# A change to a kernel

A Trainium2 kernel in Tile. Each change is traced through the code before it is run; then its result is given, and at the end why.

## The inputs

From the reference program:

~~~python
D_MODEL = 1024
BATCH = 1
SEQ = 2048
DEPTH = 1
N_MEM = 256
GRID_W = 64
HEAD_DIM = 128
D_MIX = 2 * D_MODEL
A_WIDTH = D_MIX // 2
A_HEADS = A_WIDTH // HEAD_DIM
A_KV_HEADS = A_HEADS // 4
A_GROUP = A_HEADS // A_KV_HEADS
A_KV_WIDTH = A_KV_HEADS * HEAD_DIM
Q_BLOCK = 128
ROPE_AXIS_DIM = HEAD_DIM // 2
ROPE_THETA = 10000.0
B_WIDTH = D_MIX // 4
B_HEADS = B_WIDTH // HEAD_DIM
B_QKV_WIDTH = 3 * B_WIDTH
N_DIR = 2
CONV_K = 5
CHUNK = 64
M_WIDTH = D_MIX // 4
M_HEADS = M_WIDTH // HEAD_DIM
IN_WIDTHS = (A_WIDTH, A_KV_WIDTH, A_KV_WIDTH, B_QKV_WIDTH, N_DIR * B_HEADS, N_DIR * B_HEADS, M_WIDTH, D_MIX)
IN_WIDTH = A_WIDTH + 2 * A_KV_WIDTH + B_QKV_WIDTH + 2 * N_DIR * B_HEADS + M_WIDTH + D_MIX
EPS = 1e-6
kernel_name = "hybrid_parallel_axialgqa_gdeltanet_memxattn"
_drawn_inputs = setup_inputs
def setup_inputs(seed: int = 0) -> dict:
    key = jax.random.key(seed)
    ks = jax.random.split(key, 16)
    f32 = jnp.float32
    nrm = lambda k, shp: jax.random.normal(k, shp, f32)
    dt = jnp.exp(jax.random.uniform(ks[8], (DEPTH, N_DIR, B_HEADS), f32, np.log(1e-3), np.log(1e-1)))
    return {
        "x": nrm(ks[0], (BATCH, SEQ, D_MODEL)),
        "mem": nrm(ks[1], (BATCH, N_MEM, D_MODEL)),
        "norm_pre_w": 1.0 + 0.02 * nrm(ks[2], (DEPTH, D_MODEL)),
        "w_in": nrm(ks[3], (DEPTH, D_MODEL, IN_WIDTH)) * D_MODEL ** -0.5,
        "q_norm_w": 1.0 + 0.02 * nrm(ks[4], (DEPTH, HEAD_DIM)),
        "k_norm_w": 1.0 + 0.02 * nrm(ks[5], (DEPTH, HEAD_DIM)),
        "conv_w": nrm(ks[6], (DEPTH, CONV_K, B_QKV_WIDTH)) * CONV_K ** -0.5,
        "a_log": jnp.log(jax.random.uniform(ks[7], (DEPTH, N_DIR, B_HEADS), f32, 1.0, 16.0)),
        "dt_bias": dt + jnp.log(-jnp.expm1(-dt)),
        "delta_norm_w": 1.0 + 0.02 * nrm(ks[9], (DEPTH, HEAD_DIM)),
        "mem_norm_w": 1.0 + 0.02 * nrm(ks[10], (DEPTH, D_MODEL)),
        "w_mem_kv": nrm(ks[11], (DEPTH, D_MODEL, 2 * M_WIDTH)) * D_MODEL ** -0.5,
        "w_out": nrm(ks[12], (DEPTH, D_MIX, D_MODEL)) * D_MIX ** -0.5,
        "norm_post_w": 1.0 + 0.02 * nrm(ks[13], (DEPTH, D_MODEL)),
    }
def setup_inputs(seed=0):
    import zlib
    import numpy as np
    out = dict(_drawn_inputs(seed))
    spreads = {}
    factors = {'q_norm_w': 8.0,
     'k_norm_w': 8.0,
     'delta_norm_w': 3.708,
     'mem_norm_w': 8.0,
     'norm_post_w': 3.878}
    for name, (base, spread) in spreads.items():
        noise = np.random.default_rng([zlib.crc32(name.encode()), seed]).standard_normal(out[name].shape)
        drawn = base * np.exp(spread * noise) if base else spread * noise
        out[name] = __import__('jax').numpy.asarray(drawn.astype(out[name].dtype))
    for name, factor in factors.items():
        out[name] = (out[name] * factor).astype(out[name].dtype)
    return out
~~~

## The kernel

This version passes the check below. Parts that the changes do not touch are left out, as marked.

~~~python
import math
from contextlib import ExitStack
import numpy as np
import concourse.bass as bass
import concourse.tile as tile
from concourse import mybir
from concourse._compat import with_exitstack
from concourse.masks import make_identity
# ... lines 9 to 14 stand in the diff
AX = mybir.AxisListType
PSUM = bass.MemoryType.PSUM
DRAM = bass.MemoryType.DRAM
S = 2048
D = 1024
NMEM = 256
EPS = 1e-6
SCALE = 128.0 ** -0.5
# ... lines 23 to 28 stand in the diff
    nc = tc.nc
    class Engine:
        def __init__(self, engine):
            self.engine, self.pinned = engine, False
        def __getattr__(self, name):
# ... lines 34 to 40 left out
    V, G, A, T = (Engine(e) for e in (nc.vector, nc.gpsimd, nc.scalar, nc.tensor))
# ... lines 42 to 44 left out
    def dma(to, of):
        if to.dtype == F32R:
            to, of = to.bitcast(F32), of.bitcast(F32)
        nc.sync.dma_start(to, of)
    def wdma(to, of):
        if to.dtype == F32R:
            to, of = to.bitcast(F32), of.bitcast(F32)
        nc.gpsimd.dma_start(to, of)
    const = ctx.enter_context(tc.tile_pool(name="const", bufs=1))
# ... lines 54 to 65 stand in the diff
    NI_d = scratch("NI", [2, 2, TB, 128, 2, 2, 128])
    FT_d = scratch("FT", [4, 2, 2, TB, 4, 32, 32])
    O_d = [scratch(f"Od{i}", [2, TB, 128, 2, 128]) for i in range(2)]
    ident = const.tile([128, 128], F32, name="ident")
    make_identity(nc, ident)
    identb = const.tile([128, 128], BF16, name="identb")
    V.tensor_copy(identb, ident)
    ones = const.tile([128, 128], F32, name="ones")
    V.memset(ones, 1.0)
    tri = const.tile([128, 2, 128], F32, name="tri")
    dma(tri, t["tri"])
    convw = const.tile([128, 12, 5], F32, name="convw")
    for k in range(5):
        dma(convw[:, :, k], t["conv_w"][0, k].rearrange("(c p) -> p c", p=128))
    V.tensor_scalar(convw, convw, 0.5, None, op0=ALU.mult)
    wd = const.tile([128, 1], F32, name="wd")
    dma(wd, t["delta_norm_w"].rearrange("o d -> d o"))
    V.tensor_scalar(wd, wd, 0.5, None, op0=ALU.mult)
    alog = const.tile([128, 8], F32, name="alog")
    dma(alog, t["a_log"].rearrange("o a b -> o (a b)").to_broadcast([128, 8]))
    dtb = const.tile([128, 8], F32, name="dtb")
# ... lines 87 to 92 stand in the diff
        V.tensor_scalar(x, ss, scale, eps, op0=ALU.mult, op1=ALU.add)
        V.tensor_scalar(y.bitcast(I32), x.bitcast(I32), -0.5, 1597463007.0, op0=ALU.mult, op1=ALU.add)
        for i in range(3):
            V.scalar_tensor_tensor(u, y, -0.5, y, op0=ALU.mult, op1=ALU.mult)
            V.tensor_tensor(u, u, x, op=ALU.mult)
            V.scalar_tensor_tensor(y, u, 1.5, y, op0=ALU.add, op1=ALU.mult)
        if post is not None:
            V.tensor_scalar(y, y, post, None, op0=ALU.mult)
    def load_w(pool, src, n, raw_shape, eng_lo, raws=2):
        raw = pool.tile(raw_shape, F32, tag="wraw", name="wraw", bufs=raws)
        for ap_to, ap_from in src(raw):
            wdma(ap_to, ap_from)
        hi = pool.tile(raw_shape, F32R, tag="whl", name="whi", bufs=n)
        lo = pool.tile(raw_shape, F32R, tag="whl", name="wlo", bufs=n)
        A.copy(hi, raw)
# ... lines 108 to 114 stand in the diff
    def tp_ps(name, shape=(128, 512)):
        return ps1.tile(list(shape), F32, tag="tp", name=name, bufs=4)
    hT = []
    def split_evac(ps, hi, lo, scale=None):
        if scale is None:
            A.copy(hi, ps)
            V.tensor_tensor(lo, ps, hi.bitcast(F32), op=ALU.subtract)
# ... lines 122 to 127 stand in the diff
            for wt, ht in ((hi[:, kc], 0), (hi[:, kc], 1), (lo[:, kc], 0)):
                T.matmul(ps, wt, hT[tb4][ht][:, kc, :], start=(n == 0), stop=(n == 3 * KC - 1))
                n += 1
                if n < 3 * KC:
                    yield
    w12 = ExitStack()
    wpool = w12.enter_context(tc.tile_pool(name="w12", bufs=1))
    def load_group(segs):
        width = sum(n for _, n in segs)
        res = []
        for half in range(2):
            def src(raw):
# ... lines 140 to 143 left out
            hi, lo = load_w(wpool, src, 6, [128, 4, width], G)
            res.append((hi, lo))
        return res
    def tok_proj(ps, wg, tb):
        hh, hl = hT[tb // 4]
        sl = slice((tb % 4) * 128, (tb % 4) * 128 + 128)
        n = 0
        for kc in range(KC):
            hi, lo = wg[kc // 4]
# ... lines 153 to 155 left out
    with tc.tile_pool(name="s0", bufs=1) as p:
# ... lines 157 to 172 left out
        mTt = hpool.tile([128, 2, KC, NMEM], F32R, tag="B16", name="mT", bufs=8)
# ... lines 174 to 183 left out
        for j in range(2):
            sl = slice(j * 128, j * 128 + 128)
            turned(scaled(xs[j], wmem, rst[:, j:j + 1], f"m{j}"), mT[0][:, :, sl], mT[1][:, :, sl], f"m{j}")
        dma(wpre, t["norm_pre_w"].to_broadcast([128, D]))
        def mem_group(g):
            wg = []
            for half in range(2):
                def src(raw):
# ... lines 192 to 194 left out
            for u in range(2):
                sl = slice(u * 128, u * 128 + 128)
                n = 0
                for kc in range(KC):
                    hi, lo = wg[kc // 4]
                    k = kc % 4
                    for i, (m_, w_) in enumerate(((0, hi), (1, hi), (0, lo))):
                        st, sp = (n == 0), (n == 3 * KC - 1)
                        if g < 2:
                            T.matmul(ps[:, u, :], w_[:, k, sl], mT[m_][:, kc, :], start=st, stop=sp)
# ... lines 205 to 218 stand in the diff
        wav = load_group([(1280, 256), (3072, 16)])
        hs = {}
        def tok_norm(tb):
            ss = p.tile([128, 2], F32, tag="ss", name=f"ss{tb}", bufs=2)
            rst = p.tile([128, 2], F32, tag="rst", name=f"rst{tb}", bufs=2)
            xs = []
            for j in range(2):
                xt = p.tile([128, D], F32, tag="x", name=f"x{tb + j}", bufs=3)
                dma(xt, t["x"][0, (tb + j) * 128:(tb + j + 1) * 128, :])
                row_stats(xt, ss[:, j:j + 1], f"x{tb + j}")
                xs.append(xt)
            rsqrt(p, rst, ss, [128, 2], 1.0 / D, EPS)
            for j in range(2):
                hs[tb + j] = scaled(xs[j], wpre, rst[:, j:j + 1], f"{tb + j}")
        def tok_turn(tb):
            sl = slice((tb % 4) * 128, (tb % 4) * 128 + 128)
            turned(hs.pop(tb), hT[tb // 4][0][:, :, sl], hT[tb // 4][1][:, :, sl], f"{tb}")
        def av_proj(tb):
# ... lines 237 to 254 stand in the diff
            sq = p.tile([128, 4, 2, 128], F32, tag="sq", name=f"sq{nm}")
            ss = p.tile([128, 8], F32, tag="ss", name=f"ss{nm}", bufs=2)
            rst = p.tile([128, 8], F32, tag="rst", name=f"rst{nm}", bufs=2)
            A.activation(sq, qr, AF.Square)
            V.tensor_reduce(ss, sq.rearrange("p a h d -> p (a h) d"), axis=AX.X, op=ALU.add)
            t1 = p.tile([128, 4, 2, 128], F32, tag="sq", name=f"t1{nm}")
            t2 = p.tile([128, 4, 2, 128], F32, tag="t2", name=f"t2{nm}")
            cb = ct[:, 4 * b:4 * b + 4, :].unsqueeze(2).to_broadcast([128, 4, 2, 128])
            for h in range(2):
# ... lines 264 to 266 left out
                for s_ in range(2):
                    G.tensor_tensor(t5[:, :, :, s_, :], q5[:, :, :, 1 - s_, :], s5[:, :, :, s_, :], op=ALU.mult)
            V.tensor_tensor(t1, qr, cb, op=ALU.mult)
            rsqrt(p, rst, ss, [128, 8], 1.0 / 128, EPS, post)
            V.tensor_tensor(t1, t1, t2, op=ALU.add)
            V.tensor_tensor(qr, t1, rst.rearrange("p (a h) -> p a h", h=2).unsqueeze(3).to_broadcast([128, 4, 2, 128]), op=ALU.mult)
        def qk_turn(nm, b, qr, which, g):
            for h in range(2):
# ... lines 275 to 287 stand in the diff
            st = p.tile([128, TB, 128], F32, tag="st", name=f"st{which}")
            wb = p.tile([128, 2, 128], F32, tag="wb", name=f"wb{which}")
            dma(ct, t["cos"].rearrange("(b p) d -> p b d", p=128))
            dma(st, t["sin"].rearrange("(b p) d -> p b d", p=128))
            dma(wb[:, 0, :], nw.to_broadcast([128, 128]))
            nv = nw.rearrange("o (a s d) -> o a s d", a=2, s=2)
            wv = wb[:, 1, :].rearrange("p (a s d) -> p a s d", a=2, s=2)
            for s_ in range(2):
                dma(wv[:, :, s_, :], nv[:, :, 1 - s_, :].to_broadcast([128, 2, 32]))
# ... lines 297 to 316 left out
    with tc.tile_pool(name="s2", bufs=1) as p:
# ... lines 318 to 341 left out
            th = p.tile([128, 512], F32, tag="th", name=f"th{ch}_{b}", bufs=2)
# ... lines 343 to 345 left out
        def b_turn(ch, b):
            kind, hd = ch // 4, ch % 4
            hp, hh = hd // 2, hd % 2
# ... lines 349 to 360 left out
            pt = tp_ps(f"bt{ch}_{b}", (128, 4, 128))
# ... lines 362 to 377 left out
        def b_back(ch, b):
            if (ch, b) not in kts_:
                return
            kt = kts_.pop((ch, b))
            hp, hh = (ch % 4) // 2, ch % 2
            pt = tp_ps(f"bu{ch}_{b}", (128, 4, 128))
            for j in range(4):
                T.transpose(pt[:, j, :], kt[:, j, :], ident)
# ... lines 386 to 393 stand in the diff
    w12.close()
# ... lines 395 to 408 stand in the diff
            A.activation(th, ps, AF.Tanh, scale=0.5)
            go = zp.tile([128, 512], F32, tag="go", name=f"zg{ct}_{b}", bufs=2)
            V.scalar_tensor_tensor(go, th, 1.0, ps, op0=ALU.add, op1=ALU.mult)
            wdma(gate_d[ct, :, b * 512:(b + 1) * 512], go)
            yield
    def mq_units(h):
        hi, lo = load_cols(3088 + 128 * h)
        for b in range(4):
            ps = mm_ps(f"mq{h}_{b}")
            yield from chan_proj(ps, hi, lo, b)
            mh = zp.tile([128, 512], F32R, tag="th", name=f"mqh{h}_{b}", bufs=2)
            ml = zp.tile([128, 512], F32R, tag="go", name=f"mql{h}_{b}", bufs=2)
            split_evac(ps, mh, ml, SCALE)
            wdma(mqT_d[0][h, :, b * 512:(b + 1) * 512], mh)
            wdma(mqT_d[1][h, :, b * 512:(b + 1) * 512], ml)
            yield
    def all_units():
        for ct in range(8, 12):
# ... lines 427 to 434 stand in the diff
            next(fill_units, None)
    pin(T)
    fill(FILL[0])
    def bulk(name):
        return bp.tile([128, 2, 4, TB], F32, tag=name, name=name)
    maskb = bp.tile([128, 2, 2, 128], BF16, name="maskb")
    for d in range(2):
        for h in range(2):
            V.tensor_scalar(maskb[:, d, h, :], tri[:, d, :], BIG, -BIG, op0=ALU.mult, op1=ALU.add)
    gg, ngc, gam, ngam, tail, egl, beta = (bulk(n) for n in ("gg", "ngc", "gam", "ngam", "tail", "egl", "beta"))
    with tc.tile_pool(name="s3g", bufs=1) as p:
# ... lines 446 to 453 left out
        V.tensor_tensor(ax, ax, xa, op=ALU.min)
        A.activation(u, ax, AF.Exp)
        V.tensor_scalar(s_, u, 2.0, None, op0=ALU.add)
        V.reciprocal(s_, s_)
        V.tensor_tensor(s_, s_, u, op=ALU.mult)
        V.tensor_tensor(s2, s_, s_, op=ALU.mult)
# ... lines 460 to 463 left out
        V.tensor_tensor(acc, acc, s_, op=ALU.mult)
        V.scalar_tensor_tensor(acc, xa, 0.0, acc, op0=ALU.max, op1=ALU.add)
# ... lines 466 to 475 left out
        V.tensor_tensor(ax, ax, bx, op=ALU.min)
        A.activation(u, ax, AF.Exp)
        V.tensor_scalar(u, u, 1.0, None, op0=ALU.add)
        V.reciprocal(u, u)
        V.tensor_scalar(ax, bx, 0.0, None, op0=ALU.min)
        A.activation(s_, ax, AF.Exp)
        V.tensor_tensor(beta, u, s_, op=ALU.mult)
# ... lines 483 to 496 left out
    with tc.tile_pool(name="s3a", bufs=1) as p:
# ... lines 498 to 548 left out
    with tc.tile_pool(name="s3b", bufs=1) as p:
# ... lines 550 to 680 left out
        def finish(hp, oss):
            rs = p.tile([128, 2, TB], F32, tag="ors", name=f"ors{hp}")
            hs = slice(2 * hp, 2 * hp + 2)
# ... lines 684 to 686 left out
            for c in range(0, TB, 2):
                oi = p.tile([128, 2, 2, 128], F32, tag="fi", name=f"fi{hp}_{c}")
                ga = p.tile([128, 2, 256], F32, tag="ga", name=f"ga{hp}_{c}")
# ... lines 690 to 695 left out
                pt = tp_ps(f"ot{hp}_{c}", (128, 2, 256))
# ... lines 697 to 702 left out
        done = iter(())
        for hp in range(2):
# ... lines 705 to 707 left out
            for _ in range(4):
                next(inv)
                fill(FILL[6])
            for s in range(TB):
                inv1 = inverse(hp, s + 1) if s + 1 < TB else iter(())
                next(inv1, None)
                step(hp, s, St, oss, inv, inv1, lambda: next(done, None))
                inv = inv1
            done = finish(hp, oss)
# ... lines 717 to 889 stand in the diff
            rsqrt(p, rs, ss, [128, 1], 1.0 / D, EPS)
# ... lines 891 to 918 stand in the diff
_INS = ["x", "mem", "norm_pre_w", "w_in", "q_norm_w", "k_norm_w", "conv_w", "a_log", "dt_bias",
        "delta_norm_w", "mem_norm_w", "w_mem_kv", "w_out", "norm_post_w"]
def _tables():
    inv = np.float32(10000.0) ** (-np.arange(0, 64, 2, dtype=np.float32) / np.float32(64))
    tok = np.arange(S)
    row = (tok // 64).astype(np.float32)[:, None] * inv.astype(np.float32)
    col = (tok % 64).astype(np.float32)[:, None] * inv.astype(np.float32)
    cos = np.concatenate([np.cos(row), np.cos(row), np.cos(col), np.cos(col)], axis=1).astype(np.float32)
    sin = np.concatenate([-np.sin(row), np.sin(row), -np.sin(col), np.sin(col)], axis=1).astype(np.float32)
# ... lines 928 to 943 left out
~~~

## The check

Each version is built for the chip and then run in the instruction-level simulator with its race detector on. The run must end, and the outputs must be finite and agree with the reference within bounds. A version can fail by a data race, a semaphore race, a deadlock, NaN or inf, wrong values, a read of memory that it has not written, or a refusal by the build. The simulator fills memory that was never written with NaN and refuses most reads of bytes that still belong to an earlier tile. Tile gives a tile its slot at its first write; tiles of one tag take their slots in the order in which the code first writes them, while other ready work may be reordered; a deadlock over slots is found when the kernel is built. The race detector takes semaphore waits and drains, with what follows from them, as order. Queue order serves between TensorE's matmuls and transposes, except in the row-tile case below; on another engine it does not order a compute instruction's write after an earlier compute instruction's read, whatever the distance. It also counts as data races, when nothing orders them, two engines on one PSUM bank and 32-partition quadrant, reads included; two matmuls from different row tiles of one tiling mode into one bank and quadrant; and two Pool instructions in which different Q7 cores both read or both write the same 16 partitions, the cores being counted from each operand's start partition. A wait on an engine's compute instruction covers its earlier compute instructions. Most reads of SBUF or PSUM bytes last written under another tensor's name are refused, padding included.

## Change 1, to the kernel above

~~~diff
--- before.py
+++ after.py
@@ -9,6 +9,7 @@
 F32 = mybir.dt.float32
 F32R = mybir.dt.float32r
 BF16 = mybir.dt.bfloat16
+F16 = mybir.dt.float16
 I32 = mybir.dt.int32
 AF = mybir.ActivationFunctionType
 ALU = mybir.AluOpType
@@ -23,6 +24,7 @@
 TB = S // 128
 KC = D // 128
 BIG = 1e30
+QW = 256
 FILL = (72, 2, 300, 6, 8, 4, 12)
 @with_exitstack
 def hybrid_layer(ctx: ExitStack, tc: tile.TileContext, t: dict, out, dbg=None):
@@ -54,12 +56,13 @@
     dr = ctx.enter_context(tc.tile_pool(name="dr", bufs=1, space=DRAM))
     def scratch(name, shape, dt=F32):
         return dr.tile(shape, dt, name=name)
-    qT_d = [scratch(f"qT{i}", [8, 128, S], F32R) for i in range(2)]
-    kT_d = [scratch(f"kT{i}", [2, 128, S], F32R) for i in range(2)]
-    v_d = [scratch(f"v{i}", [S, 256], F32R) for i in range(2)]
+    qT_d = scratch("qT", [8, 128, 2, S], F32R)
+    kT_d = scratch("kT", [2, 128, 2, S], F32R)
+    v_d = scratch("v", [TB, 128, 256])
+    v16_d = scratch("v16", [128, 2, TB, 256], F16)
     mqT_d = [scratch(f"mqT{i}", [4, 128, S], F32R) for i in range(2)]
     mkT_d = [scratch(f"mkT{i}", [128, 4, NMEM], F32R) for i in range(2)]
-    mv_d = [scratch(f"mv{i}", [128, 2, 512], F32R) for i in range(2)]
+    mv16_d = scratch("mv16", [128, 2, 2, 512], F16)
     gate_d = scratch("gate", [16, 128, S])
     mix_d = scratch("mix", [16, 128, S])
     bx_d = scratch("bx", [2, TB, 128, 4, 2, 128])
@@ -87,6 +90,9 @@
     dma(dtb, t["dt_bias"].rearrange("o a b -> o (a b)").to_broadcast([128, 8]))
     ab = const.tile([128, TB, 16], F32, name="ab")
     ssq = const.tile([128, 4, TB], F32, name="ssq")
+    vmax = const.tile([128, TB], F32, name="vmax")
+    mvmax = const.tile([128, 2], F32, name="mvmax")
+    vs, vcs, mvs, mvcs = (const.tile([128, 1], F32, name=n) for n in ("vs", "vcs", "mvs", "mvcs"))
     def rsqrt(pool, y, ss, shape, scale, eps, post=None):
         x = pool.tile(shape, F32, tag="rs_x", name="rs_x")
         u = pool.tile(shape, F32, tag="rs_u", name="rs_u")
@@ -108,7 +114,7 @@
         eng_lo.tensor_tensor(lo, raw, hi.bitcast(F32), op=ALU.subtract)
         return hi, lo
     p1 = ExitStack()
-    hpool = p1.enter_context(tc.tile_pool(name="hT", bufs=1))
+    hpool = ctx.enter_context(tc.tile_pool(name="hT", bufs=1))
     ps1 = p1.enter_context(tc.tile_pool(name="ps1", bufs=1, space=PSUM))
     def mm_ps(name, shape=(128, 512)):
         return ps1.tile(list(shape), F32, tag="mm", name=name, bufs=4)
@@ -122,6 +128,19 @@
         else:
             A.activation(hi, ps, AF.Copy, scale=scale)
             V.scalar_tensor_tensor(lo, ps, scale, hi.bitcast(F32), op0=ALU.mult, op1=ALU.subtract)
+    def pow2_scale(mx, s, cs, name):
+        m = const.tile([128, 2], F32, tag="p2m", name=f"p2m{name}")
+        e = const.tile([128, 1], I32, tag="p2e", name=f"p2e{name}")
+        V.tensor_reduce(m[:, 0:1], mx, axis=AX.X, op=ALU.max)
+        ps = tp_ps(f"p2{name}", (128, 130))
+        T.transpose(ps[0:1, 0:128], m[:, 0:1], ident)
+        V.tensor_reduce(m[0:1, 1:2], ps[0:1, 0:128], axis=AX.X, op=ALU.max)
+        V.tensor_scalar(m[0:1, 1:2], m[0:1, 1:2], 2.0 ** -90, None, op0=ALU.max)
+        T.matmul(ps[:, 129:130], ones[0:1, :], m[0:1, 1:2], start=True, stop=True)
+        V.tensor_copy(m[:, 0:1], ps[:, 129:130])
+        V.tensor_scalar(e, m[:, 0:1].bitcast(I32), 0x7f800000, None, op0=ALU.bitwise_and)
+        V.tensor_scalar(s.bitcast(I32), e, -1.0, float(268 << 23), op0=ALU.mult, op1=ALU.add)
+        V.tensor_scalar(cs.bitcast(I32), e, 1.0, -float(30 << 23), op0=ALU.mult, op1=ALU.add)
     def chan_proj(ps, hi, lo, tb4):
         n = 0
         for kc in range(KC):
@@ -205,14 +224,16 @@
                         else:
                             T.matmul(ps[:, u, :], mT[m_][:, kc, sl], w_[:, k, :], start=st, stop=sp)
                         n += 1
+            if g >= 2:
+                A.copy(mvt[:, :, (g - 2) * 256:(g - 1) * 256], ps)
+                V.tensor_reduce(mvmax[:, g - 2:g - 1], ps, axis=AX.XY, op=ALU.max, apply_absolute_value=True)
+                return
             hi = p.tile([128, 2, 256], F32R, tag="mo", name=f"moh{g}", bufs=1)
             lo = p.tile([128, 2, 256], F32R, tag="mo2", name=f"mol{g}", bufs=1)
             split_evac(ps, hi, lo)
             for i, x_ in enumerate((hi, lo)):
-                if g < 2:
-                    dma(mkT_d[i][:, 2 * g:2 * g + 2, :], x_)
-                else:
-                    dma(mv_d[i][:, :, (g - 2) * 256:(g - 1) * 256], x_)
+                dma(mkT_d[i][:, 2 * g:2 * g + 2, :], x_)
+        mvt = p.tile([128, 2, 512], F32, tag="mvt", name="mvt")
         for g in range(4):
             mem_group(g)
         hT.extend([hpool.tile([128, KC, 512], F32R, tag="B16", name=f"hT{i}_{b}", bufs=8) for i in range(2)] for b in range(4))
@@ -237,18 +258,26 @@
             ps = mm_ps(f"av{tb}")
             tok_proj(ps[:, 0:272], wav, tb)
             A.copy(ab[:, tb, :], ps[:, 256:272])
-            vh = p.tile([128, 256], F32R, tag="vh", name=f"vh{tb}", bufs=2)
-            vl = p.tile([128, 256], F32R, tag="vl", name=f"vl{tb}", bufs=2)
-            split_evac(ps[:, 0:256], vh, vl)
-            dma(v_d[0][tb * 128:(tb + 1) * 128, :], vh)
-            dma(v_d[1][tb * 128:(tb + 1) * 128, :], vl)
+            vt = p.tile([128, 256], F32, tag="vt", name=f"vt{tb}", bufs=2)
+            A.copy(vt, ps[:, 0:256])
+            V.tensor_reduce(vmax[:, tb:tb + 1], ps[:, 0:256], axis=AX.X, op=ALU.max, apply_absolute_value=True)
+            dma(v_d[tb], vt)
+        def mem_values():
+            pow2_scale(mvmax, mvs, mvcs, "mv")
+            mv16 = p.tile([128, 2, 2, 512], F16, tag="h", name="mv16", bufs=3)
+            A.activation(mv16[:, 0], mvt, AF.Copy, scale=mvs)
+            V.scalar_tensor_tensor(mv16[:, 1], mvt, mvs, mv16[:, 0], op0=ALU.mult, op1=ALU.subtract)
+            dma(mv16_d, mv16)
         for i in range(TB + 4):
+            if i == 6:
+                mem_values()
             if i < TB and i % 2 == 0:
                 tok_norm(i)
             if 0 <= i - 2 < TB:
                 tok_turn(i - 2)
             if 0 <= i - 4 < TB:
                 av_proj(i - 4)
+    pow2_scale(vmax, vs, vcs, "v")
     with tc.tile_pool(name="s1", bufs=1) as p:
         pending = []
         def rotate(nm, b, qr, ct, st, post):
@@ -275,13 +304,11 @@
                 pt = tp_ps(f"qt{nm}_{h}", (128, 4, 128))
                 for j in range(4):
                     T.transpose(pt[:, j, :], qr[:, j, h, :], ident)
-                hi = p.tile([128, 4, 128], F32R, tag="qhi", name=f"qhi{nm}_{h}", bufs=2)
-                lo = p.tile([128, 4, 128], F32R, tag="qlo", name=f"qlo{nm}_{h}", bufs=2)
-                split_evac(pt, hi, lo)
+                qo = p.tile([128, 2, 4, 128], F32R, tag="qo", name=f"qo{nm}_{h}", bufs=2)
+                split_evac(pt, qo[:, 0], qo[:, 1])
                 dst = (kT_d if which == 0 else qT_d)
                 hh = h if which == 0 else 2 * g + h
-                for i, x_ in enumerate((hi, lo)):
-                    dma(dst[i][hh, :, b * 512:(b + 1) * 512], x_.rearrange("p a b -> p (a b)"))
+                dma(dst[hh, :, :, b * 512:(b + 1) * 512], qo.rearrange("p i a b -> p i (a b)"))
         for which in range(2):
             nw = t["k_norm_w"] if which == 0 else t["q_norm_w"]
             ct = p.tile([128, TB, 128], F32, tag="ct", name=f"ct{which}")
@@ -386,8 +413,22 @@
             ku = p.tile([128, 4, 128], F32, tag="ku", name=f"ku{ch}_{b}")
             A.copy(ku, pt)
             dma(bx(hp, b, 0, hh), ku)
+        v32s, v16s = {}, {}
+        def v_split(tb, k):
+            if k == 0:
+                v32s[tb] = p.tile([128, 256], F32, tag="v32", name=f"v32_{tb}")
+                dma(v32s[tb], v_d[tb])
+                v16s[tb] = p.tile([128, 2, 256], F16, tag="v16", name=f"v16_{tb}")
+            elif k == 1:
+                A.activation(v16s[tb][:, 0], v32s[tb], AF.Copy, scale=vs)
+            else:
+                v = v16s.pop(tb)
+                V.scalar_tensor_tensor(v[:, 1], v32s.pop(tb), vs, v[:, 0], op0=ALU.mult, op1=ALU.subtract)
+                dma(v16_d[:, :, tb, :], v)
         slots = [(ch, b) for ch in range(12) for b in range(4)]
         for n in range(len(slots) + 6):
+            if n < 3 * TB:
+                v_split(n // 3, n % 3)
             for lag, f in ((0, b_proj), (2, b_conv), (4, b_turn), (6, b_back)):
                 if 0 <= n - lag < len(slots):
                     f(*slots[n - lag])
@@ -395,14 +436,17 @@
     p3 = ExitStack()
     wp = p3.enter_context(tc.tile_pool(name="w3", bufs=1))
     zp = p3.enter_context(tc.tile_pool(name="zp", bufs=1))
-    bp = p3.enter_context(tc.tile_pool(name="bp", bufs=1))
+    p4 = ExitStack()
+    bp = p4.enter_context(tc.tile_pool(name="bp", bufs=1))
     def load_cols(c0):
         def src(raw):
             yield raw, t["w_in"][0, :, c0:c0 + 128].rearrange("(k p) c -> p k c", p=128)
         return load_w(wp, src, 4, [128, KC, 128], G, 1)
-    def z_units(ct):
-        hi, lo = load_cols(3600 + 128 * ct)
-        for b in range(4):
+    def z_units(ct, bs=range(4), w={}):
+        if bs[0] == 0:
+            w[ct] = load_cols(3600 + 128 * ct)
+        hi, lo = w[ct]
+        for b in bs:
             ps = mm_ps(f"z{ct}_{b}")
             yield from chan_proj(ps, hi, lo, b)
             th = zp.tile([128, 512], F32, tag="th", name=f"zt{ct}_{b}", bufs=2)
@@ -427,8 +471,34 @@
             yield from z_units(ct)
         for h in range(4):
             yield from mq_units(h)
-        for ct in list(range(8)) + list(range(12, 16)):
+        for ct in list(range(8)) + [12, 13]:
             yield from z_units(ct)
+        for ct, bs in ((14, (0, 1)), (15, (0, 1))):
+            yield from z_units(ct, bs)
+        attention_loads()
+        for ct, bs in ((14, (2,)), (15, (2,)), (14, (3,)), (15, (3,))):
+            yield from z_units(ct, bs)
+    def slot(name, shape, dt=F32R):
+        return hpool.tile(shape, dt, tag="B16", name=name, bufs=8)
+    at = {}
+    def attention_loads():
+        kts = [slot("K0", [128, 2, S])]
+        at["q0"] = load_q("a0_0", 0, 0)
+        for k in range(4):
+            dma(kts[0][:, :, k * 512:(k + 1) * 512], kT_d[0, :, :, k * 512:(k + 1) * 512])
+        mt = slot("M", [128, 2, 2, 4, NMEM])
+        kts.append(slot("K1", [128, 2, S]))
+        at["PT"] = [slot(f"PT{i}", [128, 2, 2, 16, 128], F16) for i in range(3)]
+        at["v"] = slot("V", [128, 2, TB, 256], F16)
+        dma(at["v"], v16_d)
+        for i in range(2):
+            dma(mt[:, i, 0], mkT_d[i])
+        dma(kts[1], kT_d[1])
+        at["k"], at["m"] = kts, mt
+    def load_q(nm, h, q0):
+        q = zp.tile([128, 2, QW], F32R, tag="th", name=f"q{nm}", bufs=2)
+        dma(q, qT_d[h, :, :, q0:q0 + QW])
+        return q
     fill_units = all_units()
     def fill(n):
         for _ in range(n):
@@ -717,173 +787,235 @@
         for _ in done:
             fill(FILL[6])
     fill(2000)
-    p3.close()
+    p4.close()
     p1.close()
     pin(T, A, V)
-    with ExitStack() as es:
-        p = es.enter_context(tc.tile_pool(name="at", bufs=1))
-        ps2 = es.enter_context(tc.tile_pool(name="ps2", bufs=1, space=PSUM))
-        QW = 256
-        class Block:
-            def __init__(self, u, qb):
-                self.u, self.qb, self.ns = u, qb, u["ns"]
-                self.nm, self.w = f"{u['nm']}_{qb}", 512 // self.ns
-                self.banks = []
-            def score(self, k):
-                u, ns, nm = self.u, self.ns, self.nm
+    ps2 = ctx.enter_context(tc.tile_pool(name="ps2", bufs=1, space=PSUM))
+    p5 = ExitStack()
+    p = p5.enter_context(tc.tile_pool(name="at", bufs=1))
+    kts, vt, mt, PT = at["k"], at["v"], at["m"], at["PT"]
+    mv = wp.tile([128, 2, 2, 512], F16, tag="whl", name="mv16", bufs=4)
+    dma(mv, mv16_d)
+    DVE_KEYS = 1536
+    def pair_ps(name):
+        return ps2.tile([128, 2, 512], F32, tag="s", name=name, bufs=3)
+    class Block:
+        def __init__(self, u, qb):
+            self.u, self.qb, self.nm = u, qb, f"{u['nm']}_{qb}"
+            self.halves = []
+        def score(self, k, j):
+            u, nm = self.u, self.nm
+            if j == 0:
+                self.halves.append(pair_ps(f"s{nm}_{k}"))
+            ps = self.halves[k]
+            parts = ((0, 0), (0, 1), (1, 0))
+            if u["mem"]:
+                for g in range(2):
+                    for n, (a, b) in enumerate(parts):
+                        T.matmul(ps[:, j, g * 256:(g + 1) * 256], mt[:, a, 1, 2 * j + g, k * 128:(k + 1) * 128], mt[:, b, 0, 2 * j + g, :],
+                                 start=(n == 0), stop=(n == 2))
+            else:
+                o = (2 * k + j) * 512
+                for n, (a, b) in enumerate(parts):
+                    T.matmul(ps[:, j, :], u["q"][:, a, self.qb * 128:(self.qb + 1) * 128], u["k"][:, b, o:o + 512], start=(n == 0), stop=(n == 2))
+        def top(self, k):
+            ps = self.halves[k]
+            if self.u["mem"]:
                 if k == 0:
-                    self.mx = p.tile([128, 4, ns], F32, tag=f"mx{ns}", name=f"mx{nm}", bufs=3)
-                    if ns == 1:
-                        self.nmx = p.tile([128, 1], F32, tag="nmx", name=f"nmx{nm}", bufs=3)
-                ps = ps2.tile([128, ns, self.w], F32, tag="s", name=f"s{nm}_{k}", bufs=5)
-                for g in range(ns):
-                    for n, (a, b) in enumerate(((0, 0), (0, 1), (1, 0))):
-                        T.matmul(ps[:, g], u["q"](a, self.qb, k, g), u["k"](b, k, g), start=(n == 0), stop=(n == 2))
-                V.tensor_reduce(self.mx[:, k], ps, axis=AX.X, op=ALU.max, negate=(ns > 1))
-                self.banks.append(ps)
-                if k == 3 and ns == 1:
-                    V.tensor_reduce(self.nmx, self.mx[:, :, 0], axis=AX.X, op=ALU.max, negate=True)
-            def expo(self, k):
-                ns, nm = self.ns, self.nm
+                    self.mx = p.tile([128, 2, 4], F32, tag="mxm", name=f"mx{self.nm}", bufs=2)
+                V.tensor_reduce(self.mx[:, k], ps.rearrange("p a (g c) -> p (a g) c", g=2), axis=AX.X, op=ALU.max, negate=True)
+                return
+            if k == 0:
+                self.mx = p.tile([128, 3], F32, tag="mx", name=f"mx{self.nm}", bufs=3)
+            V.tensor_reduce(self.mx[:, k:k + 1], ps.rearrange("p a c -> p (a c)"), axis=AX.X, op=ALU.max)
+            if k == 1:
+                V.tensor_reduce(self.mx[:, 2:3], self.mx[:, 0:2], axis=AX.X, op=ALU.max, negate=True)
+        def expo(self, k):
+            if k == 0:
+                self.P = p.tile([128, 2, 1024], F32, tag="P", name=f"P{self.nm}", bufs=3)
+            ps = self.halves[k]
+            if self.u["mem"]:
                 if k == 0:
-                    self.sm = p.tile([128, 4, ns], F32, tag=f"sm{ns}", name=f"sm{nm}", bufs=3)
-                    self.P = p.tile([128, 4, ns, self.w], F32, tag="P", name=f"P{nm}", bufs=3)
-                for g in range(ns):
-                    A.activation(self.P[:, k, g], self.banks[k][:, g], AF.Exp, bias=self.nmx if ns == 1 else self.mx[:, k, g:g + 1],
-                                 accum_out=self.sm[:, k, g:g + 1])
-                if k == 3:
-                    if ns == 1:
-                        self.rv = p.tile([128, 1], F32, tag="rv", name=f"rv{nm}", bufs=3)
-                        V.tensor_reduce(self.rv, self.sm[:, :, 0], axis=AX.X, op=ALU.add)
-                        V.reciprocal(self.rv, self.rv)
-                    else:
-                        V.reciprocal(self.sm, self.sm)
-            def scale(self, k):
-                ns = self.ns
-                r = self.rv.to_broadcast([128, self.w]).unsqueeze(1) if ns == 1 else self.sm[:, k].unsqueeze(2).to_broadcast([128, ns, self.w])
-                G.tensor_tensor(self.P[:, k], self.P[:, k], r, op=ALU.mult)
-            def turn(self, k):
-                u, nm = self.u, self.nm
-                if k == 0 and self.qb == 0:
-                    u["PT"] = [p.tile([128, 16 // self.ns, QW], F32R, tag=f"PT{i}{self.ns}", name=f"PT{i}{u['nm']}", bufs=3 - self.ns) for i in range(2)]
-                P = self.P[:, k].rearrange("p g w -> p (g w)")
-                pt = ps2.tile([128, 4, 128], F32, tag="tp", name=f"pt{nm}_{k}", bufs=2)
-                for j in range(4):
-                    T.transpose(pt[:, j, :], P[:, j * 128:(j + 1) * 128], ident)
-                kb, qb = (k, self.qb) if self.ns == 1 else (k % 2, k // 2)
-                dst = [u["PT"][i][:, 4 * kb:4 * kb + 4, qb * 128:(qb + 1) * 128] for i in range(2)]
-                A.copy(dst[0], pt)
-                V.tensor_tensor(dst[1], pt, dst[0].bitcast(F32), op=ALU.subtract)
-        def value(u):
-            q0 = u["q0"]
-            for ct, kbs, val in u["out"]:
-                nm = f"{u['nm']}_{ct}"
-                ga = p.tile([128, QW], F32, tag="ga", name=f"ga{nm}", bufs=2)
-                dma(ga, gate_d[ct, :, q0:q0 + QW])
-                po = ps2.tile([128, 512], F32, tag="pv", name=f"pv{nm}")
-                n, last = 0, 3 * len(kbs) - 1
-                for i, kb in enumerate(kbs):
-                    for vi, pi in ((0, 0), (0, 1), (1, 0)):
-                        T.matmul(po[:, 0:QW], val(vi, i), u["PT"][pi][:, kb, :], start=(n == 0), stop=(n == last))
-                        n += 1
-                    if i == len(kbs) - 1:
-                        ot = p.tile([128, QW], F32, tag="ot", name=f"ot{nm}", bufs=2)
-                        V.scalar_tensor_tensor(ot, po[:, 0:QW], 0.5, ga, op0=ALU.mult, op1=ALU.mult)
-                        dma(mix_d[ct, :, q0:q0 + QW], ot)
-                    if i % 2:
-                        yield
-        def load_q(u):
-            nm, src, hs, q0 = u["nm"], u["src"], u["heads"], u["q0"]
-            n = len(hs)
-            qt = [p.tile([128, n, QW], F32R, tag=f"q{i}{n}", name=f"q{i}{nm}", bufs=2 if n == 1 else 1) for i in range(2)]
+                    self.sm = p.tile([128, 2, 4], F32, tag="smm", name=f"sm{self.nm}", bufs=2)
+                for g in range(4):
+                    A.activation(self.P[:, k, g * 256:(g + 1) * 256], ps[:, g // 2, (g % 2) * 256:(g % 2) * 256 + 256], AF.Exp,
+                                 bias=self.mx[:, k, g:g + 1], accum_out=self.sm[:, k, g:g + 1])
+                return
+            if k == 0:
+                self.sm = p.tile([128, 3], F32, tag="sm", name=f"sm{self.nm}", bufs=3)
+            A.activation(self.P[:, k], ps.rearrange("p a c -> p (a c)"), AF.Exp, bias=self.mx[:, 2:3], accum_out=self.sm[:, k:k + 1])
+        def total(self):
+            sm = self.sm
+            if self.u["mem"]:
+                V.tensor_scalar(sm, sm, 2.0 ** -15, None, op0=ALU.mult)
+                V.reciprocal(sm, sm)
+                for k in range(2):
+                    P4 = self.P[:, k].rearrange("p (g c) -> p g c", g=4)
+                    G.tensor_tensor(P4, P4, sm[:, k].unsqueeze(2).to_broadcast([128, 4, 256]), op=ALU.mult)
+                return
+            V.tensor_scalar(sm[:, 2:3], sm[:, 0:1], sm[:, 1:2], 2.0 ** -15, op0=ALU.add, op1=ALU.mult)
+            V.reciprocal(sm[:, 2:3], sm[:, 2:3])
+        def high(self):
+            hl = self.hl = p.tile([128, 2, S], F16, tag="hl", name=f"hl{self.nm}", bufs=2)
+            P = self.P.rearrange("p a c -> p (a c)")
+            if self.u["mem"]:
+                A.copy(hl[:, 0], P)
+            else:
+                A.activation(hl[:, 0], P, AF.Copy, scale=self.sm[:, 2:3])
+            self.pt = PT[self.u["n"] % 3][:, self.qb]
+            nc.sync.dma_start_transpose(self.pt[:, 0], hl[:, 0])
+        def low(self):
+            hl, n = self.hl, DVE_KEYS
+            P = self.P.rearrange("p a c -> p (a c)")
+            if self.u["mem"]:
+                V.tensor_tensor(hl[:, 1], P, hl[:, 0], op=ALU.subtract)
+            else:
+                r = self.sm[:, 2:3]
+                G.tensor_tensor(P[:, n:], P[:, n:], r.to_broadcast([128, S - n]), op=ALU.mult)
+                G.tensor_tensor(hl[:, 1, n:], P[:, n:], hl[:, 0, n:], op=ALU.subtract)
+                V.scalar_tensor_tensor(hl[:, 1, :n], P[:, :n], r, hl[:, 0, :n], op0=ALU.mult, op1=ALU.subtract)
+            nc.sync.dma_start_transpose(self.pt[:, 1], hl[:, 1])
+    def value(u):
+        q0, nm, pt = u["q0"], u["nm"], PT[u["n"] % 3]
+        if u["mem"]:
+            ga = wp.tile([128, 4, QW], F32, tag="whl", name=f"ga{nm}", bufs=4)
+            to = gate_d[12:16, :, q0:q0 + QW].rearrange("h p q -> p h q"), mix_d[12:16, :, q0:q0 + QW].rearrange("h p q -> p h q")
+            pt = pt[:, 0].rearrange("p i (b h k) q -> p i b h k q", b=2, h=4)
+            outs = [([(mv[:, :, kb, m * 128:(m + 1) * 128], pt[:, :, :, m, kb, :]) for kb in range(2)], ga[:, m], mvcs) for m in range(4)]
+        else:
+            h = u["h"]
+            ga = zp.tile([128, QW], F32, tag="go", name=f"ga{nm}", bufs=2)
+            to = gate_d[h, :, q0:q0 + QW], mix_d[h, :, q0:q0 + QW]
+            kv = slice((h // 4) * 128, (h // 4) * 128 + 128)
+            outs = [([(vt[:, :, kb, kv], pt[:, :, :, kb, :].rearrange("p b i q -> p i b q")) for kb in range(16)], ga, vcs)]
+        dma(ga, to[0])
+        for m, (prods, g, cs) in enumerate(outs):
+            po = ps2.tile([128, 2, 256], F32, tag="pv", name=f"pv{nm}_{m}", bufs=2)
+            n, last = 0, 3 * len(prods) - 1
+            for i, (v, x) in enumerate(prods):
+                for vi, pi in ((0, 0), (0, 1), (1, 0)):
+                    T.matmul(po[:, 0].rearrange("p (b q) -> p b q", b=2), v[:, vi], x[:, pi], start=(n == 0), stop=(n == last))
+                    n += 1
+                if i == len(prods) - 1:
+                    V.scalar_tensor_tensor(g, po[:, 0], cs, g, op0=ALU.mult, op1=ALU.mult)
+                    if m == len(outs) - 1:
+                        dma(to[1], ga)
+                if i % 2:
+                    yield
+    units = []
+    for n in range(64):
+        h, q0 = n // 8, (n % 8) * QW
+        units.append(dict(nm=f"a{h}_{q0}", mem=False, h=h, q0=q0, k=kts[h // 4]))
+        if n % 4 == 3 and n < 32:
+            q0 = (n // 4) * QW
+            units.append(dict(nm=f"m{q0}", mem=True, q0=q0))
+    for n, u in enumerate(units):
+        u["n"] = n
+    blocks = [Block(u, qb) for u in units for qb in range(1 if u["mem"] else 2)]
+    values = []
+    def value_slot():
+        while values:
+            if next(values[0], 0) is None:
+                return
+            values.pop(0)
+    def load_unit(u):
+        if u["mem"]:
             for i in range(2):
-                dma(qt[i], src[i][hs[0]:hs[0] + n, :, q0:q0 + QW].rearrange("h d q -> d h q"))
-            if n == 1:
-                u["q"] = lambda a, qb, k, g: qt[a][:, 0, qb * 128:(qb + 1) * 128]
-            else:
-                u["q"] = lambda a, qb, k, g: qt[a][:, 2 * (k % 2) + g, (k // 2) * 128:(k // 2) * 128 + 128]
-        vt = [p.tile([128, TB, 256], F32R, tag=f"V{i}", name=f"V{i}") for i in range(2)]
-        kts = [[p.tile([128, S], F32R, tag=f"K{i}{kv}", name=f"K{i}{kv}") for i in range(2)] for kv in range(2)]
-        for k in range(4):
-            for i in range(2):
-                dma(kts[0][i][:, k * 512:(k + 1) * 512], kT_d[i][0, :, k * 512:(k + 1) * 512])
-        for i in range(2):
-            dma(vt[i], v_d[i].rearrange("(b p) d -> p b d", p=128))
-        mk = [p.tile([128, 4, NMEM], F32R, tag=f"mk{i}", name=f"mk{i}") for i in range(2)]
-        mv = [p.tile([128, 2, 512], F32R, tag=f"mv{i}", name=f"mv{i}") for i in range(2)]
-        for i in range(2):
-            dma(mk[i], mkT_d[i])
-            dma(mv[i], mv_d[i])
-        for i in range(2):
-            dma(kts[1][i], kT_d[i][1])
-        units = []
-        for h in range(8):
-            kv = h // 4
-            for q0 in range(0, S, QW):
-                units.append(dict(nm=f"a{h}_{q0}", nqb=2, ns=1, q0=q0, src=qT_d, heads=[h],
-                                  k=lambda b, k, g, kv=kv: kts[kv][b][:, k * 512:(k + 1) * 512],
-                                  out=[(h, range(16), lambda i, kb, kv=kv: vt[i][:, kb, kv * 128:(kv + 1) * 128])]))
-            q0 = h * QW
-            units.append(dict(nm=f"m{q0}", nqb=1, ns=2, q0=q0, src=mqT_d, heads=[0, 1, 2, 3],
-                              k=lambda b, k, g: mk[b][:, 2 * (k % 2) + g, :],
-                              out=[(12 + m, (2 * m, 2 * m + 1), lambda i, kb, m=m: mv[i][:, kb, m * 128:(m + 1) * 128]) for m in range(4)]))
-        blocks = [Block(u, qb) for u in units for qb in range(u["nqb"])]
-        values = []
-        def value_slot():
-            while values:
-                if next(values[0], 0) is None:
-                    return
-                values.pop(0)
-        for i in range(len(blocks) + 4):
-            def at(lag):
-                return blocks[i - lag] if 0 <= i - lag < len(blocks) else None
-            new, ex, sc, tu = at(0), at(1), at(2), at(3)
-            if new and new.qb == 0:
-                load_q(new.u)
-            for k in range(4):
+                dma(mt[:, i, 1], mqT_d[i][:, :, u["q0"]:u["q0"] + QW].rearrange("h d q -> d h q"))
+        else:
+            u["q"] = at.pop("q0", None) or load_q(u["nm"], u["h"], u["q0"])
+    wo, mhl, first = [], [], []
+    def load_wo(kc, pool, raws, eng):
+        raw = pool.tile([128, D], F32, tag="wraw", name=f"wor{kc}", bufs=raws)
+        dma(raw, t["w_out"][0, kc * 128:(kc + 1) * 128, :])
+        hi, lo = (wo[kc // 4][i][:, kc % 4] for i in range(2))
+        A.copy(hi, raw)
+        eng.tensor_tensor(lo, raw, hi.bitcast(F32), op=ALU.subtract)
+    def load_mix(tb, kcs, m, raw, eng):
+        k0, k1 = kcs
+        raw = raw[:, 0:(k1 - k0) * 128].rearrange("p (k c) -> p k c", c=128)
+        dma(raw, mix_d[k0:k1, :, tb * 128:(tb + 1) * 128].rearrange("k p c -> p k c"))
+        A.copy(m[:, 0], raw)
+        eng.tensor_tensor(m[:, 1], raw, m[:, 0].bitcast(F32), op=ALU.subtract)
+    def out_mm(ps, m, k, w, kc, hf):
+        for i, (m_, w_) in enumerate(((0, 0), (0, 1), (1, 0))):
+            T.matmul(ps[:, hf, :], m[:, m_, k, :], w[w_][:, kc % 4, hf * 512:(hf + 1) * 512], start=(kc == 0 and i == 0), stop=(kc == 15 and i == 2))
+    early = []
+    def prefetch(n):
+        if n == 44:
+            wo.append([slot(f"wo{i}_0", [128, 4, D]) for i in range(2)])
+            mhl.append(slot("mhl0", [128, 2, 16, 128]))
+        if n in (44, 46, 48, 50):
+            load_wo((n - 44) // 2, wp, 1, G)
+        if n in (52, 54, 56):
+            tb = (n - 52) // 2
+            early.append(wp.tile([128, 2, 4, 128], F32R, tag="whl", name=f"me{tb}", bufs=4))
+            load_mix(tb, (0, 4), early[tb], wp.tile([128, D], F32, tag="wraw", name=f"mer{tb}", bufs=1), G)
+        if n in (66, 68, 70):
+            k = {66: 8, 68: 12, 70: 4}[n]
+            load_mix(0, (k, k + 4), mhl[0][:, :, k:k + 4, :], wp.tile([128, D], F32, tag="wraw", name=f"mr0_{k}", bufs=1), G)
+    def fillers():
+        for tb in range(3):
+            first.append(pair_ps(f"o{tb}"))
+            for kc in range(4):
+                for hf in range(2):
+                    out_mm(first[tb], early[tb], kc, wo[0], kc, hf)
+                    yield
+    filler = fillers()
+    load_unit(units[0])
+    for i in range(len(blocks) + 4):
+        def lag(n):
+            return blocks[i - n] if 0 <= i - n < len(blocks) else None
+        new, ex, sp = lag(0), lag(1), lag(2)
+        if new and new.qb == 0:
+            prefetch(new.u["n"])
+            if new.u["n"] + 1 < len(units):
+                load_unit(units[new.u["n"] + 1])
+        if i == len(blocks):
+            wo.append([slot(f"wo{j}_1", [128, 4, D]) for j in range(2)])
+        if i > len(blocks):
+            load_wo(i - len(blocks) + 3, wp, 1, G)
+        for k in range(2):
+            if ex:
+                ex.expo(k)
+            if new:
+                for j in range(2):
+                    new.score(k, j)
+                new.top(k)
+            if k == 1:
                 if ex:
-                    ex.expo(k)
-                if new:
-                    new.score(k)
-                if sc:
-                    sc.scale(k)
-                if tu:
-                    tu.turn(k)
-                value_slot()
-            if tu and tu.qb == tu.u["nqb"] - 1:
-                values.append(value(tu.u))
-        while values:
+                    ex.total()
+                if sp:
+                    sp.high()
+                    sp.low()
+            if not new:
+                for _ in range(3):
+                    next(filler, None)
             value_slot()
+            value_slot()
+        done = lag(3)
+        if done and done.qb == (0 if done.u["mem"] else 1):
+            values.append(value(done.u))
+    while values:
+        value_slot()
+    for _ in filler:
+        pass
+    p5.close()
+    p3.close()
     pin()
     with ExitStack() as es:
         p = es.enter_context(tc.tile_pool(name="op", bufs=1))
-        ps3 = es.enter_context(tc.tile_pool(name="ps3", bufs=1, space=PSUM))
-        wo = [[p.tile([128, 4, D], F32R, tag="wo", name=f"wo{i}_{k}", bufs=8) for i in range(2)] for k in range(4)]
-        mx = {}
-        def load_wo(kc):
-            raw = p.tile([128, D], F32, tag="wraw", name=f"wor{kc}", bufs=2)
-            dma(raw, t["w_out"][0, kc * 128:(kc + 1) * 128, :])
-            hi, lo = (wo[kc // 4][i][:, kc % 4] for i in range(2))
-            A.copy(hi, raw)
-            (G if kc % 3 == 2 else V).tensor_tensor(lo, raw, hi.bitcast(F32), op=ALU.subtract)
-        def load_mix(tb):
-            sl = slice(tb * 128, tb * 128 + 128)
-            mr = p.tile([128, 16, 128], F32, tag="mr", name=f"mr{tb}", bufs=2)
-            dma(mr, mix_d[:, :, sl].rearrange("k p c -> p k c"))
-            mh = p.tile([128, 16, 128], F32R, tag="mh", name=f"mh{tb}", bufs=2)
-            ml = p.tile([128, 16, 128], F32R, tag="ml", name=f"ml{tb}", bufs=2)
-            A.copy(mh, mr)
-            V.tensor_tensor(ml, mr, mh.bitcast(F32), op=ALU.subtract)
-            mx[tb] = (mh, ml)
-        def out_mm(ps, tb, kc, hf):
-            w, (mh, ml) = wo[kc // 4], mx[tb]
-            for i, (m_, w_) in enumerate(((mh, w[0]), (mh, w[1]), (ml, w[0]))):
-                T.matmul(ps[:, hf, :], m_[:, kc, :], w_[:, kc % 4, hf * 512:(hf + 1) * 512], start=(kc == 0 and i == 0), stop=(kc == 15 and i == 2))
+        mhl.append(slot("mhl1", [128, 2, 16, 128]))
+        wo.append([slot(f"wo{i}_2", [128, 4, D]) for i in range(2)])
+        wo.append([p.tile([128, 4, D], F32R, name=f"wo{i}_3") for i in range(2)])
+        def load_rows(tb, k0=0):
+            m = mhl[tb % 2]
+            load_mix(tb, (k0, 16), m[:, :, k0:, :], p.tile([128, 2048], F32, tag="mr", name=f"mr{tb}"), V)
         def finish(ps, tb):
             sl = slice(tb * 128, tb * 128 + 128)
             xt = p.tile([128, D], F32, tag="x", name=f"rx{tb}", bufs=2)
             dma(xt, t["x"][0, sl, :])
-            ot = p.tile([128, 2, 512], F32, tag="wraw", name=f"ot{tb}", bufs=2)
+            ot = p.tile([128, 2, 512], F32, tag="ot", name=f"ot{tb}", bufs=2)
             ss = p.tile([128, 1], F32, tag="ss", name=f"pss{tb}", bufs=2)
             rs = p.tile([128, 1], F32, tag="rs", name=f"prs{tb}", bufs=2)
             A.activation(ot, ps, AF.Square, accum_out=ss)
@@ -891,28 +1023,24 @@
             V.scalar_tensor_tensor(ot, ps, rs, wpost.rearrange("p (a b) -> p a b", a=2), op0=ALU.mult, op1=ALU.mult)
             V.tensor_tensor(xt, xt, ot.rearrange("p a b -> p (a b)"), op=ALU.add)
             dma(out[0, sl, :], xt)
-        def out_ps(tb):
-            return ps3.tile([128, 2, 512], F32, tag="o", name=f"o{tb}", bufs=3)
-        load_mix(0)
-        load_wo(0)
-        load_mix(1)
-        first = [out_ps(0), out_ps(1)]
-        for kc in range(16):
-            if kc:
-                load_wo(kc)
+        load_rows(1, 4)
+        wpost = p.tile([128, D], F32, tag="wpost", name="wpost")
+        for kc in range(4, 16):
+            if kc > 6:
+                load_wo(kc, p, 3, G if kc % 3 == 2 else V)
             for tb in range(2):
                 for hf in range(2):
-                    out_mm(first[tb], tb, kc, hf)
-        wpost = p.tile([128, D], F32, tag="wpost", name="wpost")
+                    out_mm(first[tb], mhl[tb], kc, wo[kc // 4], kc, hf)
         dma(wpost, t["norm_post_w"].to_broadcast([128, D]))
         for tb in range(2):
             finish(first[tb], tb)
         for tb in range(2, TB):
-            load_mix(tb)
-            ps = out_ps(tb)
+            k0 = 4 if tb == 2 else 0
+            load_rows(tb, k0)
+            ps = first[2] if tb == 2 else pair_ps(f"o{tb}")
             for hf in range(2):
-                for kc in range(16):
-                    out_mm(ps, tb, kc, hf)
+                for kc in range(k0, 16):
+                    out_mm(ps, mhl[tb % 2], kc, wo[kc // 4], kc, hf)
             finish(ps, tb)
     if dbg is not None:
         dbg(locals())
~~~

### Trace

1. The diff in order.
 - F16, QW. Scratch becomes `qT_d`/`kT_d` with a hi/lo axis, `v_d` fp32, `v16_d`, `mv16_d`.
 - Const tiles `vmax`, `mvmax`, `vs`, `vcs`, `mvs`, `mvcs`; `hpool` moves to `ctx`.
 - `pow2_scale` uses a "tp" bank and const tags p2m, p2e.
 - `mem_group` for g>=2 keeps `mvt`; `av_proj` keeps `vt`; `mem_values` uses tag "h"; `qk_turn` writes `qo`; `v_split` runs in s2.
 - z units 14 and 15 are split; `attention_loads` takes B16 slots.
 - Attention is rewritten with DMA transposes, PSUM tags "s" (3x2 banks) and "pv" (2 banks).
 - The output projection starts early, with `wo` and `mhl` in B16.

2. Arithmetic of `pow2_scale`. Let E be the exponent field of the maximum. `s` holds (268-E)<<23, so s = 2^(141-E). A maximum in [2^(E-127), 2^(E-126)) scales into [2^14, 2^15), inside fp16. `cs` holds (E-30)<<23, so cs = 2^(E-157) and s*cs = 2^-16. P carries 2^15, because the sum is multiplied by 2^-15 and then inverted. The product is 2^-1, the old 0.5. The 2^-90 floor gives E=37, so 231 and 7 are both legal exponents. All integers are multiples of 2^23 below 2^32, exact in the fp32 ALU. The mask is an integer immediate in raw-bit mode, where the Trainium skill says an immediate is a raw pattern.

3. Who writes its inputs? `m[:, 0:1]` comes from the reduce. The transpose writes ps[0, 0:128], row 0 of column 1 is reduced from it, and the K=1 matmul writes column 129. Column 128 and other rows of `m[:,1]` are never read. The matmul waits on VectorE work that reads the transpose, and both stationary operands start at partition 0, so two row tiles do not meet. `mvmax` columns 0 and 1 come from g=2 and 3, `vmax` columns from all 16 `av_proj` calls. Closed.

4. Tag "h" at i=6: h4 and h5 are live, and mv16 (2*2*512*2 = 4096 B) takes the third slot. h6 then waits for mv16's DMA or for `tok_turn(4)`. Does either need h6? No: mv16 needs only `mvt` and `mvs`, and `tok_turn(4)` only h4. No cycle.

5. `v_split`: n=0,1,2 load, high, low for tb 0; n=45..47 do tb 15. `v16_d[:, :, tb, :]` takes [128,2,256], all blocks covered. `vs` is written before s1.

6. B16 slots of 16384 B. z14 and z15 over b 0,1 finish before `attention_loads`, and every other unit has finished too, so four hT tiles are free: K0, V, M, K1 are written first. `K` is 2*2048*4, `M` 2*2*4*256*4, `PT` 2*2*16*128*2, `V` 2*16*256*2 bytes: 16384 each. PT0..2 follow when b 2,3 are done, leaving one slot. whl holds w14 and w15 together: 4 tiles, 4 bufs. q0 keeps one "th" slot; the later z units alternate in the other. No cycle.

7. At unit 44: mem units end at index 39 and K0's last unit is 38. The free slots are spare, K0 and M, for wo0_0, wo1_0, mhl0. For wo*_1, i=137 writes after the last K1 score (i=135) and `value` of unit 69 (blocks 130,131; appended i=134; run i=135,136). So K1 and PT0 free up. mhl1 and wo*_2 then take V, PT1, PT2. Total 8. Closed by count.

8. PT ring: can unit u+3 overwrite before `value(u)` is issued? Unit u on blocks b,b+1 is appended at b+4 and run in b+5,b+6 with four slots each (8 yields). Unit u+3 starts at b+6, or b+5 with a mem unit between, so `high` comes at b+8 or b+7. A mem unit takes 4 yields for its one block, so no backlog grows. Closed.

9. Layouts. Attention: `pt[:, :, :, kb, :]` is p b i q, rearranged to p i b q. Mem: columns are k*1024 + head*256 + key, matching "(b h k)" with b=2, h=4, k=2. Score [:, j, g*256] is head 2j+g, and `top` and `expo` use that order. `mv[:, :, kb, m*128:]` matches `mvt[:, u, ...]`. Both mem groups in a bank run one after the other; the second start clears bits, not data.

10. PSUM: 6+2 = 8 banks. In block i, score(0) takes the third pair and score(1) the one freed by `expo(0)`, emitted before it. Fillers: o0 at i=136 after expo(0); o1 at the ninth step, i=137, after expo(1). They remain open through kc=15; `first[2]` resumes at k0=4. After `finish(first[0])` pair o3 may follow.

11. DMA transposes: are two streams in flight? The Trainium skill (DMA: Bandwidth & Descriptors) warns of corruption between streams. Both calls are `nc.sync`, one stream, 2-byte dtype, destination SBUF, 128 partitions. Closed.

12. Early mix reads: n=52..56 read heads 0..3, finished by unit 38. n=66 and 68 read 8..15: delta and mem. n=70 reads heads 4..7 for tb 0: head 7 q0=0 is unit 64, blocks 120,121, valued by i=126; unit 70 starts at i=132. mhl0 therefore holds 4..15, and `early` 0..3. whl at n=56: mv is dead, three me tiles fit.

13. GpSimd operands in the new code: `P`, `hl`, `sm`, weights, mix rows, all SBUF starting at partition 0. In `low` its in-place multiply of P follows ScalarE's read of P through the tile's WAR edge. VectorE reads at most one PSUM tensor each time.

14. Space in the output stage: B16 131072, wo_3 32768, mr 8192, wraw 12288, x 8192, ot 8192, wpost 4096, small 192, const 4224: 209216 of about 212,800. Fits by about 3,600. Attention: 131072 + 20480 + 8192 + P 24576 + hl 16384 + const 4224 = 204928 plus small tiles. Fits.

15. Space in s0: const 4224, B16 131072, w12 34816, x and h 24576, mo and mo2 4096, mvt 4096, vt 2048 give 204928, so about 7,900 remain. `wmem` and `wpre` need 8192 if separate and 4096 if they share a tag; those lines are left out. The load of `wpre` after the last use of `wmem` fits one shared buffer. Growth there is 2048 plus about 300 B of const. Undecided by printed lines.

16. Weighing: no order, index or scale fault was found. The riskiest new access is the B16 reuse by `wo` and PT, closed by the slot counts of steps 6 to 8. What remains is the s0 space and acceptance of ScalarE Copy with a pointer scale. The forecast is a pass.

Verdict before the run: it passes the check (chance of passing: 74 in 100).

### Result

The version passed the check.

## Why change 1 passed

A near version produced NaN or inf:

~~~text
NonfiniteError: mix_70 has 16384 nan elements, 25%
~~~

From that version to this one:

~~~diff
--- before.py
+++ after.py
@@ -952,8 +952,7 @@
             early.append(wp.tile([128, 2, 4, 128], F32R, tag="whl", name=f"me{tb}", bufs=4))
             load_mix(tb, (0, 4), early[tb], wp.tile([128, D], F32, tag="wraw", name=f"mer{tb}", bufs=1), G)
-        if n in (66, 68):
-            k0 = 4 if n == 66 else 8
-            for k in (k0, k0 + 4) if n == 68 else (k0,):
-                load_mix(0, (k, k + 4), mhl[0][:, :, k:k + 4, :], wp.tile([128, D], F32, tag="wraw", name=f"mr0_{k}", bufs=1), G)
+        if n in (66, 68, 70):
+            k = {66: 8, 68: 12, 70: 4}[n]
+            load_mix(0, (k, k + 4), mhl[0][:, :, k:k + 4, :], wp.tile([128, D], F32, tag="wraw", name=f"mr0_{k}", bufs=1), G)
     def fillers():
         for tb in range(3):
@@ -1028,5 +1027,5 @@
         wpost = p.tile([128, D], F32, tag="wpost", name="wpost")
         for kc in range(4, 16):
-            if kc > 7:
+            if kc > 6:
                 load_wo(kc, p, 3, G if kc % 3 == 2 else V)
             for tb in range(2):
~~~

The easiest break is reading a mix row before its store has been issued. `prefetch(n)` runs at the start of a unit's first block. Head 7 with q0=0 is unit 64, on blocks 120 and 121. Its `value` is appended at the end of i=124, and the eighth slot, in i=126, issues `dma(to[1], ga)`.

The near version loaded rows 4 to 7 at n=66, which is i=124 and ahead of that append. Tile orders accesses as the code traces them, so the read has no earlier write to wait for. The load covers 4*128*128 = 65536 elements. One missing head is 16384, or 25%, exactly the message; the head is inferred from that count. The line `k = {66: 8, 68: 12, 70: 4}[n]` moves this load to i=132, six blocks after the store. Rows 8 to 15 are already complete at n=66 and n=68.

The second hunk closes another gap. `load_wo(i - len(blocks) + 3, wp, 1, G)` runs for i=137 to 139, so kc 4, 5 and 6. Under `kc > 7` nothing printed loads kc=7, although `out_mm` reads it; `kc > 6` does. That gap comes from the code alone; the message does not show it (not run separately).

On a chip. No chip run of this version is shown, and a pass in the simulator leaves that open.

The trace in hindsight. Step 12 decided it: "unit 64, blocks 120,121, valued by i=126; unit 70 starts at i=132" recounts exactly, and the near run shows what an earlier load does. Step 7 counted the slots of `wo` but no step checked that every kc from 0 to 15 is loaded; the missing check is kc=7, covered by `kc > 6`. Step 16 called the B16 reuse the riskiest access, while the near run points at the mix read. The pass settles the s0 space left open in step 15, which rested on left-out lines; the three "h" buffers of step 4 are printed as `bufs=3` in `mem_values`. It also settles that the build accepts ScalarE Copy with a pointer scale.

To carry over. When a prefetch of DRAM results moves into the loop that produces them, count the iteration in which each row's store is issued against the one that issues the load. When a load loop is split in pieces, check that the index ranges meet without a gap.
